# A change to a kernel

A Trainium2 kernel in raw Bass. Each change is traced through the code before it is run; then its result is given, and at the end why.

## The inputs

From the reference program:

~~~python
D_MODEL = 1024
BATCH = 1
SEQ = 1024
DEPTH = 2
GROUP_W = D_MODEL // 4
SSM_HEADS = 4
SSM_HEAD_DIM = GROUP_W // SSM_HEADS
SSM_GROUPS = 2
SSM_STATE = 128
SSM_CONV = 4
SSM_CHUNK = 128
SSM_XBC = GROUP_W + 2 * SSM_GROUPS * SSM_STATE
MLA_HEADS = 4
MLA_NOPE = 64
MLA_ROPE = 32
MLA_V = GROUP_W // MLA_HEADS
MLA_Q_RANK = 256
MLA_KV_RANK = 128
RET_HEADS = 4
RET_DK = 64
RET_DV = GROUP_W // RET_HEADS
RET_CHUNK = 128
NSA_HEADS = 4
NSA_DK = 64
NSA_DV = GROUP_W // NSA_HEADS
NSA_CMP_LEN = 32
NSA_CMP_STRIDE = 16
NSA_CMP_HID = 256
NSA_SLC_LEN = 64
NSA_TOPN = 16
NSA_WIN = 512
D_FF = 4 * D_MODEL
Q_BLOCK = 128
ROPE_THETA = 10000.0
EPS = 1e-5
NEG_INF = -1e30
FORCED_SCORE = 1e9
DEEPNORM_ALPHA = (2.0 * DEPTH) ** 0.25
DEEPNORM_BETA = (8.0 * DEPTH) ** -0.25
D_IN = sum(IN_SPLITS)
kernel_name = 'hybrid_ssd_mla_retention_nsa'
~~~

The reference program's inputs, by name, type and shape:

~~~text
x: float32 [1, 1024, 1024]
ln_emb_g: float32 [1024]
ln_emb_b: float32 [1024]
w_in: float32 [2, 1024, 3120]
conv_w: float32 [2, 4, 768]
conv_b: float32 [2, 768]
dt_bias: float32 [2, 4]
a_log: float32 [2, 4]
d_skip: float32 [2, 4]
ssm_norm_g: float32 [2, 256]
q_norm_g: float32 [2, 256]
w_uq: float32 [2, 256, 384]
kv_norm_g: float32 [2, 128]
w_ukv: float32 [2, 128, 512]
cmp_pe_k: float32 [2, 32, 64]
cmp_w1_k: float32 [2, 2048, 256]
cmp_w2_k: float32 [2, 256, 64]
cmp_pe_v: float32 [2, 32, 64]
cmp_w1_v: float32 [2, 2048, 256]
cmp_w2_v: float32 [2, 256, 64]
w_out: float32 [2, 1024, 1024]
ln1_g: float32 [2, 1024]
ln1_b: float32 [2, 1024]
w_mlp1: float32 [2, 1024, 4096]
w_mlp2: float32 [2, 4096, 1024]
ln2_g: float32 [2, 1024]
ln2_b: float32 [2, 1024]
~~~

## The kernel

This version passes the check below. Parts that the changes do not touch are left out, as marked.

~~~python
from collections import namedtuple
from contextlib import ExitStack, contextmanager
import numpy as np
import concourse.bass as bass
from concourse import mybir
F32 = mybir.dt.float32
F32R = mybir.dt.float32r
ACT = mybir.ActivationFunctionType
ALU = mybir.AluOpType
AX = mybir.AxisListType
P = 128
D = 1024
T = 1024
DEPTH = 2
NT = T // P
KT = D // P
GW = D // 4
H = 4
HD = GW // H
STATE = 128
XBC = GW + 2 * 2 * STATE
CONV = 4
QR, KVR, ROPE, NOPE = 256, 128, 32, 64
QD = NOPE + ROPE
DFF = 4 * D
CMP_LEN, CMP_STRIDE, CMP_HID, WIN = 32, 16, 256, 512
NCMP = (T - CMP_LEN) // CMP_STRIDE + 1
EPS = 1e-5
MASKED = -2.0 ** 100
ALPHA = (2.0 * DEPTH) ** 0.25
SLOPES = [2.0 ** (-8.0 * (h + 1) / H) for h in range(H)]
SPLITS = dict(z=GW, xbc=XBC, dt=H, cq=QR, ckv=KVR, kr=ROPE, rq=GW, rk=GW, rv=GW, rg=GW,
# ... lines 33 to 39 stand in the diff
    def rope(dim):
        inv = f(10000.0) ** (-np.arange(0, dim, 2, dtype=f) / f(dim))
        ang = (tok[:, None] * inv[None, :]).astype(f)
        return np.concatenate([np.cos(ang), np.sin(ang)], 1).astype(f).reshape(NT, P, dim)
    p = np.arange(P)
    log_gamma = np.log1p(-np.exp2(-5.0 - np.arange(H)))
    gamma_chunk = np.exp(P * log_gamma)
    xi = np.exp((p + 1)[:, None] * log_gamma[None])
    scale = HD ** -0.5
    n = np.arange(NCMP + 1)
    qpos = np.arange(T).reshape(NT, P)
    valid = (n * CMP_STRIDE + CMP_LEN - 1 <= qpos[:, :, None]) & (n < NCMP)
    mask_cmp = np.where(valid, 0, MASKED).transpose(1, 0, 2)
    diag, far = (np.where(ok, 0, MASKED) for ok in (p[None, :] <= p[:, None], p[None, :] > p[:, None]))
    slopes = np.array(SLOPES)
    qrows = np.stack([np.broadcast_to(slopes[:, None], (H, NT)), -slopes[:, None] * (np.arange(NT) * P)])
    krows = np.zeros((HD, 3, T))
# ... lines 57 to 61 left out
    pick = np.broadcast_to((np.arange(3 * H)[:, None] % H == np.arange(H))[:, :, None], (3 * H, H, P))
# ... lines 63 to 81 left out
def phase(nc, *names):
    first = min(nc.free_semaphores)
    sems = [nc.alloc_semaphore(n, num=first + i) for i, n in enumerate(names)]
# ... lines 85 to 90 left out
def ordered(eng, sem):
    done = [0]
    def step(instruction):
        done[0] += 1
        instruction.then_inc(sem, 1)
        eng.wait_ge(sem, done[0])
# ... lines 97 to 103 left out
def norm_tiles(nc, c, tag):
    sb = lambda n, shape: c.enter_context(nc.sbuf_tensor(f"{tag}_{n}", shape, F32))
    return Norm(sb("stats", [P, NT, 2, 6]), sb("mv", [P, NT, 2]), sb("var", [P, NT]), sb("rstd", [P, NT]),
                sb("shift", [P, NT]), sb("power", [P, 1]), sb("gain", [P, D]), sb("bias", [P, D]))
def embed(nc, x, gain, bias, h, residual, hi, lo, ident):
    with ExitStack() as c:
# ... lines 110 to 114 left out
        with nc.Block() as block:
# ... lines 116 to 126 left out
            def _(dve):
# ... lines 128 to 135 left out
                def finish(t):
                    dve.wait_ge(s.centred, t + 1)
                    dve.tensor_tensor(h[:, t, :], h[:, t, :], n.gain[:], ALU.mult).then_inc(s.scaled, 1)
                    dve.wait_ge(s.scaled, t + 1)
                    dve.tensor_tensor(h[:, t, :], h[:, t, :], n.bias[:], ALU.add).then_inc(s.normed, 1)
                def lows(t):
                    for half in range(2):
                        g = 2 * t + half
                        dve.wait_ge(s.hi_copied, g + 1)
                        part = slice(4 * half, 4 * half + 4)
                        dve.tensor_tensor(lo[:, part, t * P:(t + 1) * P], tr[:, g % 8, :].rearrange("p (k n) -> p k n", k=4),
                                          hi[:, part, t * P:(t + 1) * P].bitcast(F32), ALU.subtract).then_inc(s.lo_copied, 1)
# ... lines 148 to 170 left out
            def _(act):
# ... lines 172 to 177 left out
                for t in range(NT):
                    act.wait_ge(s.shift_ready, t + 1)
                    act.activation(h[:, t, :], h[:, t, :], ACT.Identity, bias=n.shift[:, t:t + 1],
                                   scale=n.rstd[:, t:t + 1]).then_inc(s.centred, 1)
# ... lines 182 to 199 left out
def dense(nc, l, w, h, residual, hi, lo, hi_at, ident, out_rows):
    w_out, w1, w2 = w["w_out"], w["w_mlp1"], w["w_mlp2"]
    last = out_rows is not None
    store_to = out_rows if last else residual
    with ExitStack() as c:
        n1 = norm_tiles(nc, c, f"norm{l}")
        tr = c.enter_context(nc.psum_tensor(f"dense{l}_tr", [P, 4, 512], F32))
        acc = c.enter_context(nc.psum_tensor(f"dense{l}_acc", [P, 4, 512], F32))
# ... lines 208 to 234 left out
        def low_half(dve, m, half):
            t, part, g = m % NT, slice(4 * half, 4 * half + 4), 2 * m + half
# ... lines 237 to 243 left out
        def centre(act, m):
            t = m % NT
            act.wait_ge(s.shift_ready, m + 1)
            act.activation(h[:, t, :], h[:, t, :], ACT.Identity, bias=n1.shift[:, t:t + 1],
                           scale=n1.rstd[:, t:t + 1]).then_inc(s.centred, 1)
# ... lines 249 to 266 left out
        with ExitStack() as c1:
            sb1 = lambda n, shape, dt=F32R: c1.enter_context(nc.sbuf_tensor(f"out{l}_{n}", shape, dt))
# ... lines 269 to 271 left out
            with nc.Block() as block:
# ... lines 273 to 298 left out
                def _(pe):
# ... lines 300 to 308 left out
                    def products(t, half, k):
                        out, cols = acc[:, (2 * t + half) % 4, :], slice(half * 512, (half + 1) * 512)
# ... lines 311 to 368 left out
                def _(dve):
                    def y_lows(t):
                        for half in range(2):
                            g, part = 2 * t + half, slice(4 * half, 4 * half + 4)
# ... lines 373 to 375 left out
                    def add(t):
                        for half in range(2):
                            m = 2 * t + half
                            part = h[:, t, half * 512:(half + 1) * 512]
# ... lines 380 to 410 left out
        with ExitStack() as c1:
            sb1 = lambda n, shape, dt=F32R: c1.enter_context(nc.sbuf_tensor(f"mlp{l}_{n}", shape, dt))
# ... lines 413 to 606 left out
    for first, end, n in ((COL["cq"], COL["rq"], 2), (COL["nq"], D_IN, 3)):
        cuts = [first + 2 * round((end - first) * i / (2 * n)) for i in range(n + 1)]
        groups += [Group(b - a, [(a, b - a, 0)]) for a, b in zip(cuts, cuts[1:])]
    assert sum(g.width for g in groups) == D_IN
    return groups
def mixers(nc, l, proj, tab, w, ident, hi, lo, y):
# ... lines 613 to 617 left out
    assert max(g.width for g in groups[GR:]) <= GW
# ... lines 619 to 623 left out
    with ExitStack() as c:
        sb = lambda n, shape, dt=F32: c.enter_context(nc.sbuf_tensor(f"{tag}_{n}", shape, dt))
        place = -(-nc.sbuf_base // 32) * 32
# ... lines 627 to 638 left out
        upto, later, mask = sb("upto", [P, P]), sb("later", [P, P]), sb("mask", [P, H, P])
# ... lines 640 to 655 left out
        acc = [c.enter_context(nc.psum_tensor(f"{tag}_acc{i}", [P, 512], F32)) for i in range(3)]
# ... lines 657 to 675 left out
        def chunk_at(unit, first, step, n=NT):
            t, j = divmod(unit - first, step)
            return (t, j) if 0 <= t < n else (None, None)
        with nc.Block() as block:
# ... lines 680 to 894 left out
            def _(act):
# ... lines 896 to 905 left out
                def take_x(ch, half):
# ... lines 907 to 910 left out
                    cols = slice(half * 512, (half + 1) * 512)
                    act.activation(xT[:, ch % 2, CONV - 1 + half * 512:CONV - 1 + (half + 1) * 512], acc[unit % 3][:], ACT.Copy)
                    act.activation(conv[:, ch % 2, cols], acc[unit % 3][:], ACT.Identity, bias=cb[:, ch:ch + 1],
                                   scale=cw[:, ch, CONV - 1:CONV]).then_inc(s.taken, 1)
# ... lines 915 to 1005 left out
            def _(dve):
# ... lines 1007 to 1011 left out
                done = [0]
                def step(i):
                    done[0] += 1
                    i.then_inc(s.dt_step, 1)
                    dve.wait_ge(s.dt_step, done[0])
# ... lines 1017 to 1034 left out
                def sums():
# ... lines 1036 to 1051 left out
                def silu(ch):
                    dve.wait_ge(s.tanh_done, ch + 1)
                    for half in range(2):
                        cols = slice(half * 512, (half + 1) * 512)
# ... lines 1056 to 1125 left out
                def rotate(t):
# ... lines 1127 to 1131 left out
                    if t:
                        dve.wait_ge(s.rotated, 2 * t)
# ... lines 1134 to 1138 left out
                    dve.tensor_tensor(t4[:], x2, cos, ALU.mult).then_inc(s.products, 1)
                    dve.wait_ge(s.products, t + 1)
                    if t >= 2:
                        dve.wait_ge(s.qk_turned, t - 1)
                        dve.wait_ge(s.kv_ready, t - 1)
                    dve.tensor_tensor(qk[:, t % 2, :, 0:HD // 2], t1[:], t2[:], ALU.subtract).then_inc(s.rotated, 1)
                    dve.tensor_tensor(qk[:, t % 2, :, HD // 2:HD], t3[:], t4[:], ALU.add).then_inc(s.rotated, 1)
                    dve.wait_ge(s.rotated, 2 * t + 2)
                    k_here = qk[:, t % 2, H:2 * H, :]
                    dve.tensor_tensor(k_here, k_here, per(kfac[:]), ALU.mult).then_inc(s.k_scaled, 1)
                def retention(t, j):
# ... lines 1150 to 1158 left out
                    elif j == 2:
                        if t < NT - 1:
# ... lines 1161 to 1164 left out
                            for half in range(2):
                                rows = slice(HD * half, HD * (half + 1))
                                for n in range(2):
                                    here = rstate[rows, n, HD * half:HD * (half + 1)]
# ... lines 1169 to 1180 left out
                def retention_mean(t):
# ... lines 1182 to 1184 left out
                    dve.tensor_reduce(rss[:, t % 2, :], off[:], AX.X, ALU.add).then_inc(s.ret_summed, 1)
# ... lines 1186 to 1205 left out
                for unit in range(UT, R0 + RSTEP * (NT + 1)):
# ... lines 1207 to 1216 left out
                    if j is not None:
# ... lines 1218 to 1224 left out
                    if j is not None:
                        retention(t, j)
                    t, j = chunk_at(unit + 2, R0, RSTEP)
                    if j == 0:
                        rotate(t)
def latent(nc, tag, proj, tab, w, ident, y):
# ... lines 1231 to 1237 stand in the diff
            sb1 = lambda n, shape: c1.enter_context(nc.sbuf_tensor(f"{tag}_{n}", shape, F32))
            ps1 = lambda n, shape: c1.enter_context(nc.psum_tensor(f"{tag}_{n}", shape, F32))
            lat = sb1("lat", [P, NT, QR + KVR + ROPE])
            rope = sb1("rope", [P, NT, ROPE])
            wq, wkv = sb1("wq", [P, 2, H * QD]), sb1("wkv", [P, H * (NOPE + HD)])
# ... lines 1243 to 1245 left out
            qt, kt = sb1("qt", [P, NT, H, QD]), sb1("kt", [P, NT, H, QD])
            HR = ROPE // 2
            t1, t2, t3, t4 = (sb1(f"t{i}", [P, NT, H + 1, HR]) for i in range(4))
            pc, pq, pkv = ps1("pc", [P, 2, 512]), ps1("pq", [P, 512]), ps1("pkv", [P, 512])
            pT = ps1("pT", [P, 4, H, P])
# ... lines 1251 to 1257 stand in the diff
                def _(sp):
                    sp.dma_start(lat[:], tokens(proj, COL["cq"], COL["rq"])).then_inc(s.lat_loaded, 16)
                    sp.dma_start(wq[:], w["w_uq"].rearrange("(k p) n -> p k n", p=P)).then_inc(s.loaded, 16)
                    sp.dma_start(wkv[:], w["w_ukv"]).then_inc(s.loaded, 16)
# ... lines 1262 to 1266 left out
                    sp.dma_start(pick[:], tab["t_pick"][0:H]).then_inc(s.loaded, 16)
                @block.gpsimd
                def _(pool):
                    step = ordered(pool, s.pool_step)
                    pool.memset(power[:], -0.5).then_inc(s.power_set, 1)
# ... lines 1272 to 1279 stand in the diff
                    pool.wait_ge(s.power_set, 1)
                    pool.wait_ge(s.meaned, 2)
                    pool.tensor_tensor(rr[:], ss[:], power[:], ALU.pow).then_inc(s.rooted, 1)
                @block.scalar
                def _(act):
# ... lines 1285 to 1289 left out
                    for t in range(NT):
                        act.wait_ge(s.up_ready, t + 1)
                        act.activation(qt[:, t, :, :], pq[:, 0:H * QD].rearrange("p (h d) -> p h d", d=QD),
                                       ACT.Copy).then_inc(s.q_out, 1)
                        act.activation(kt[:, t, :, 0:NOPE], pkv[:].rearrange("p (h d) -> p h d", h=H)[:, :, 0:NOPE],
                                       ACT.Copy).then_inc(s.k_out, 1)
# ... lines 1296 to 1303 stand in the diff
                    dve.wait_ge(s.power_set, 2)
                    for k in range(2):
                        dve.tensor_scalar(wq[:, k, :], wq[:, k, :], gq[:, k:k + 1], None, ALU.mult).then_inc(s.weighted, 1)
                    dve.tensor_scalar(wkv[:], wkv[:], gkv[:, 0:1], None, ALU.mult).then_inc(s.weighted, 1)
# ... lines 1308 to 1326 left out
                    cos = lambda n: rope[:, :, 0:HR].unsqueeze(2).to_broadcast([P, NT, n, HR])
                    sin = lambda n: rope[:, :, HR:ROPE].unsqueeze(2).to_broadcast([P, NT, n, HR])
                    q1, q2 = qt[:, :, :, NOPE:NOPE + HR], qt[:, :, :, NOPE + HR:QD]
                    kr = lat[:, :, QR + KVR:].unsqueeze(2)
                    for src1, src2, a0, n in ((q1, q2, 0, H), (kr[:, :, :, 0:HR], kr[:, :, :, HR:ROPE], H, 1)):
                        dst = slice(a0, a0 + n)
# ... lines 1333 to 1335 left out
                        dve.tensor_tensor(t4[:, :, dst, :], src2, cos(n), ALU.mult).then_inc(s.products, 1)
                    dve.wait_ge(s.products, 2)
                    dve.tensor_tensor(q1, t1[:, :, 0:H, :], t2[:, :, 0:H, :], ALU.subtract).then_inc(s.rotated, 1)
                    dve.tensor_tensor(q2, t3[:, :, 0:H, :], t4[:, :, 0:H, :], ALU.add).then_inc(s.rotated, 1)
                    for h in range(H):
                        dve.tensor_tensor(kt[:, :, h, NOPE:NOPE + HR], t1[:, :, H, :], t2[:, :, H, :], ALU.subtract).then_inc(s.rotated, 1)
# ... lines 1342 to 1349 stand in the diff
                        pe.wait_ge(s.normed, t + 1)
                        if t >= 2:
                            pe.wait_ge(s.c_copied, t - 1)
                        for k in range(3):
                            mm = pe.transpose(pc[:, t % 2, k * P:(k + 1) * P], lat[:, t, k * P:(k + 1) * P], ident[:])
# ... lines 1355 to 1357 left out
                    for t in range(NT):
# ... lines 1359 to 1364 left out
                        pe.matmul(pq[:, 0:H * QD], cT[:, t % 2, 0, :], wq[:, 0, :], start=True, stop=False)
                        pe.matmul(pq[:, 0:H * QD], cT[:, t % 2, 1, :], wq[:, 1, :], start=False, stop=True)
                        pe.matmul(pkv[:], cT[:, t % 2, 2, :], wkv[:], start=True, stop=True).then_inc(s.up_ready, 1)
                    pe.wait_ge(s.rotated, 2 + 2 * H)
                    for t in range(NT):
                        if t >= 2:
                            pe.wait_ge(s.q_copied, t - 1)
                            pe.wait_ge(s.k_copied, t - 1)
                        for h in range(H):
                            pe.transpose(pT[0:QD, 2 * (t % 2), h, :], qt[:, t, h, :], ident[:])
# ... lines 1375 to 1392 stand in the diff
    for i in range(NT):
        for b, br in enumerate(branches):
            tiles = br.tiles(i)
            for part in range(0, len(tiles), 4):
                some = tiles[part:part + 4]
                fit = 1 << ((512 // (len(some) * br.width)).bit_length() - 1)
# ... lines 1399 to 1424 stand in the diff
                pool.memset(parts[:], 3e38).then_inc(s.parts_set, 1)
            @block.tensor
            def _(pe):
                def maxima(which):
# ... lines 1429 to 1497 stand in the diff
                    for i, at in which:
                        b, some, h0, nh, part = pieces[i][at]
# ... lines 1500 to 1551 stand in the diff
    NB = 3
    with ExitStack() as c:
        sb = lambda n, shape, dt=F32: c.enter_context(nc.sbuf_tensor(f"{tag}_{n}", shape, dt))
        off = COL["nq"]
        q1, q2 = sb("q1", [P, H, T], F32R), sb("q2", [P, H, T], F32R)
        widths = [NK, T, T]
        k1, k2, k3 = ([sb(f"k{m}{b}", [P, widths[b]], F32R) for b in range(NB)] for m in (1, 2, 3))
        v = [sb("v0", [NK, HD + 1]), sb("v1", [P, NT, HD + 1]), sb("v2", [P, NT, HD + 1])]
        masks, mask_cmp = sb("masks", [P, 4, P], F32R), sb("mask_cmp", [P, NT, NK], F32R)
        mask_cmp_T = sb("mask_cmp_T", [NK, NT, P], F32R)
        identr, pick = sb("identr", [P, P], F32R), sb("pick", [NB * H, H, P])
        gates = sb("gates", [P, NT, H, 3])
        with ExitStack() as c1:
            sb1 = lambda n, shape: c1.enter_context(nc.sbuf_tensor(f"{tag}_{n}", shape, F32))
            ps1 = lambda n, shape: c1.enter_context(nc.psum_tensor(f"{tag}_{n}", shape, F32))
            raw = sb1("raw", [P, NT, D_IN - off])
            cols = lambda n: raw[:, :, COL[n] - off:COL[n] - off + SPLITS[n]]
# ... lines 1569 to 1583 left out
            with nc.Block() as block:
# ... lines 1585 to 1600 left out
                def _(pool):
                    step = ordered(pool, s.pool_step)
# ... lines 1603 to 1607 left out
                    pool.memset(k3[0][:].bitcast(F32), 0.0).then_inc(s.zeroed, 1)
# ... lines 1609 to 1629 left out
                def _(pe):
                    pe.wait_ge(s.loaded, 176)
                    pe.wait_ge(s.raw_loaded, 16)
                    pe.transpose(ph[:, 0, 0:CMP_LEN], pe_in[:], ident[0:CMP_LEN, 0:CMP_LEN]).then_inc(s.pe_turned, 1)
# ... lines 1634 to 1672 left out
                def _(act):
                    act.wait_ge(s.raw_loaded, 16)
                    act.activation(gates[:].rearrange("p t h b -> p t (h b)"), cols("gate"), ACT.Tanh, scale=0.5).then_inc(s.gate_tanh, 1)
                    for n in range(4):
                        act.wait_ge(s.turned, n + 3)
                        act.activation(k1[1 + n // 2][0:HD, (n % 2) * 512:(n % 2 + 1) * 512],
                                       pk[0:HD, n % 2, :, :].rearrange("p a b -> p (a b)"), ACT.Copy).then_inc(s.k_lo, 1)
                    act.wait_ge(s.half_read, 2)
                    for i in range(2):
                        act.activation(th[:, i, :, :], ph[:, i, 0:P].rearrange("p (a n) -> p a n", a=2)[:, :, 0:NCMP], ACT.Tanh,
                                       scale=0.5).then_inc(s.tanh_ready, 1)
                    for t in range(NT):
                        act.wait_ge(s.q_turned, t + 1)
                        act.activation(q1[0:HD, :, t * P:(t + 1) * P], pq[:, t % 2, :, :], ACT.Copy, scale=float(HD ** -0.5)).then_inc(s.q_hi, 1)
                    act.wait_ge(s.cmp_ready, 1)
                    act.wait_ge(s.zeroed, 1)
                    act.activation(k1[0][0:HD, 0:NCMP], pcmp[:, 0, 0:NCMP], ACT.Copy, scale=0.5).then_inc(s.cmp_hi, 1)
                    act.activation(v[0][0:NCMP, 0:HD], pcmp[0:NCMP, 1, 0:HD], ACT.Copy, scale=0.5)
                @block.vector
                def _(dve):
# ... lines 1693 to 1699 left out
                    for g0 in range(2):
# ... lines 1701 to 1705 left out
                        if g0 == 0:
                            for n in range(4):
                                b, here = 1 + n // 2, slice((n % 2) * 512, (n % 2 + 1) * 512)
                                dve.wait_ge(s.k_lo, n + 1)
                                dve.tensor_tensor(k2[b][HD:P, here], pk[0:HD, n % 2, :, :].rearrange("p a b -> p (a b)"),
                                                  k1[b][0:HD, here].bitcast(F32), ALU.subtract).then_inc(s.kv_copied, 1)
                                dve.sem_inc(s.k_hi, 1)
                    dve.wait_ge(s.zeroed, 1)
                    for b, part in ((1, "vs"), (2, "vw")):
                        dve.tensor_copy(v[b][:, :, 0:HD], cols(part))
                    dve.wait_ge(s.gate_tanh, 1)
                    dve.tensor_scalar(gates[:], gates[:], 0.5, 0.5, ALU.mult, ALU.add).then_inc(s.gated, 1)
                    dve.wait_ge(s.gated, 1)
                    dve.wait_ge(s.loaded, 176)
                    dve.tensor_tensor(gates[:, :, :, 0], gates[:, :, :, 0], any_cmp[:].unsqueeze(2).to_broadcast([P, NT, H]), ALU.mult)
# ... lines 1721 to 1725 left out
                    for t in range(NT):
                        here = slice(t * P, (t + 1) * P)
                        dve.wait_ge(s.q_hi, t + 1)
                        dve.scalar_tensor_tensor(q1[HD:P, :, here], pq[:, t % 2, :, :], HD ** -0.5, q1[0:HD, :, here].bitcast(F32),
                                                 ALU.mult, ALU.subtract).then_inc(s.q_lo, 1)
# ... lines 1731 to 1757 stand in the diff
    with ExitStack() as c:
        ident = c.enter_context(nc.sbuf_tensor("ident", [P, P], F32))
        h = c.enter_context(nc.sbuf_tensor("h", [P, NT, D], F32))
        hi_at = -(-nc.sbuf_base // 32) * 32
        hi = nc.alloc_sbuf_tensor_at("x_hi", [P, KT, T], F32R, offset=hi_at)
        lo = nc.alloc_sbuf_tensor_at("x_lo", [P, KT, T], F32R, offset=hi_at + 4 * KT * T)
        halves = lambda name: nc.sbuf_tensor(f"x_place_{name}", [P, 2, KT, T], F32)
        with phase(nc, "ident_loaded") as s, nc.Block() as block:
            @block.sync
            def _(sp):
                sp.dma_start(ident[:], tab["t_ident"]).then_inc(s.ident_loaded, 16)
                sp.wait_ge(s.ident_loaded, 16)
        with halves("embed"):
            embed(nc, a["x"][0], a["ln_emb_g"], a["ln_emb_b"], h, residual, hi, lo, ident)
        for l in range(DEPTH):
            w = {n: a[n][l] for n in a if n not in ("x", "ln_emb_g", "ln_emb_b")}
            with halves(f"mixers{l}"):
                mixers(nc, l, proj, tab, w, ident, hi, lo, h)
            latent(nc, f"mla{l}", proj, tab, w, ident, h[:, :, GW:2 * GW])
# ... lines 1777 to 1793 left out
~~~

## The check

Each version is built for the chip and then run in the instruction-level simulator with its race detector on. The run must end, and the outputs must be finite and agree with the reference within bounds. A version can fail by a data race, a semaphore race, a deadlock, NaN or inf, wrong values, a read of memory that it has not written, or a refusal by the build. The simulator fills memory that was never written with NaN and refuses most reads of bytes that still belong to an earlier tile.

## Change 1, to the kernel above

~~~diff
--- before.py
+++ after.py
@@ -33,7 +33,8 @@
               nq=GW, kc=HD, vc=HD, ks=HD, vs=HD, kw=HD, vw=HD, gate=3 * H)
 COL = dict(zip(SPLITS, np.cumsum([0] + list(SPLITS.values()))[:-1].tolist()))
 D_IN = sum(SPLITS.values())
-Branch = namedtuple("Branch", "width tiles score mask score_T mask_T values ident m_rows")
+Branch = namedtuple("Branch", "width tiles score mask")
+Sum = namedtuple("Sum", "width need keys first score_T mask_T values dest gate add")
 def shape_tables():
     f = np.float32
     tok = np.arange(T, dtype=f)
@@ -1231,7 +1232,8 @@
     with ExitStack() as c:
         sb = lambda n, shape: c.enter_context(nc.sbuf_tensor(f"{tag}_{n}", shape, F32))
         sbr = lambda n, shape: c.enter_context(nc.sbuf_tensor(f"{tag}_{n}", shape, F32R))
-        qT, kT = sb("qT", [QD + H, H, T]), sb("kT", [QD + H, H, T])
+        qh, kh = sbr("qh", [QD + H, H, T]), sbr("kh", [QD + H, H, T])
+        ql, kl = sbr("ql", [QD, H, T]), sbr("kl", [QD, H, T])
         masks, identr = sbr("masks", [P, 2, P]), sbr("identr", [P, P])
         v, pick = sb("v", [P, NT, H, HD + 1]), sb("pick", [H, H, P])
         with ExitStack() as c1:
@@ -1251,7 +1253,7 @@
             masks_in = sb1("masks_in", [P, 2, P])
             s = c1.enter_context(phase(nc, "lat_loaded", "loaded", "squared", "meaned", "rooted", "power_set", "weighted",
                                        "normed", "c_turned", "c_copied", "up_ready", "q_out", "k_out", "v_out",
-                                       "products", "rotated", "qk_turned", "q_copied", "k_copied", "pool_step"))
+                                       "products", "rotated", "qk_turned", "q_high", "k_high", "q_copied", "k_copied", "pool_step"))
             x = lambda ap, r: ap[:, :, :, r]
             with nc.Block() as block:
                 @block.sync
@@ -1272,8 +1274,7 @@
                     pool.wait_ge(s.power_set, 1)
                     pool.memset(v[:], 1.0).then_inc(s.power_set, 1)
                     pool.wait_ge(s.power_set, 2)
-                    step(pool.memset(qT[QD:QD + H, :, :], 0.0))
-                    step(pool.memset(kT[QD:QD + H, :, :], 1.0))
+                    step(pool.memset(kh[QD:QD + H, :, :].bitcast(F32), 1.0))
                     pool.wait_ge(s.loaded, 112)
                     step(pool.tensor_copy(masks[:], masks_in[:]))
                     step(pool.tensor_copy(identr[:], ident[:]))
@@ -1296,8 +1297,9 @@
                     for t in range(NT):
                         act.wait_ge(s.qk_turned, t + 1)
                         here = slice(t * P, (t + 1) * P)
-                        act.activation(qT[0:QD, :, here], pT[0:QD, 2 * (t % 2), :, :], ACT.Copy,
-                                       scale=float(QD ** -0.5)).then_inc(s.q_copied, 1)
+                        act.activation(qh[0:QD, :, here], pT[0:QD, 2 * (t % 2), :, :], ACT.Copy,
+                                       scale=float(QD ** -0.5)).then_inc(s.q_high, 1)
+                        act.activation(kh[0:QD, :, here], pT[0:QD, 2 * (t % 2) + 1, :, :], ACT.Copy).then_inc(s.k_high, 1)
                 @block.vector
                 def _(dve):
                     dve.wait_ge(s.loaded, 112)
@@ -1342,8 +1344,12 @@
                         dve.tensor_tensor(kt[:, :, h, NOPE + HR:QD], t3[:, :, H, :], t4[:, :, H, :], ALU.add).then_inc(s.rotated, 1)
                     for t in range(NT):
                         here = slice(t * P, (t + 1) * P)
-                        dve.wait_ge(s.qk_turned, t + 1)
-                        dve.tensor_copy(kT[0:QD, :, here], pT[0:QD, 2 * (t % 2) + 1, :, :]).then_inc(s.k_copied, 1)
+                        dve.wait_ge(s.q_high, t + 1)
+                        dve.scalar_tensor_tensor(ql[:, :, here], pT[0:QD, 2 * (t % 2), :, :], QD ** -0.5, qh[0:QD, :, here].bitcast(F32),
+                                                 ALU.mult, ALU.subtract).then_inc(s.q_copied, 1)
+                        dve.wait_ge(s.k_high, t + 1)
+                        dve.tensor_tensor(kl[:, :, here], pT[0:QD, 2 * (t % 2) + 1, :, :], kh[0:QD, :, here].bitcast(F32),
+                                          ALU.subtract).then_inc(s.k_copied, 1)
                 @block.tensor
                 def _(pe):
                     def turn(t):
@@ -1375,18 +1381,20 @@
                             mm = pe.transpose(pT[0:QD, 2 * (t % 2) + 1, h, :], kt[:, t, h, :], ident[:])
                         mm.then_inc(s.qk_turned, 1)
         def score(i, h, a, z):
-            return qT[:, h, i * P:(i + 1) * P], kT[:, h, a * P:(z + 1) * P]
-        def score_T(i, kt, out):
-            here, keys = slice(i * P, (i + 1) * P), slice(kt * P, (kt + 1) * P)
-            passes = []
-            for h in range(H):
-                passes.append((out[:, h, :], kT[:, h, keys], qT[:, h, here], h == 0, True))
-            return passes
-        attend(nc, tag, y, [Branch(
-            P, lambda i: list(range(i + 1)), score, lambda i, kt: masks[:, 0, :] if kt == i else None,
-            score_T, lambda i, kt: masks[:, 1, :] if kt == i else None, lambda kt, h: v[:, kt, h, :], identr,
-            lambda i: qT[QD:QD + H, :, i * P:(i + 1) * P])], ident, pick[:], None)
-def attend(nc, tag, y, branches, ident, pick, gates):
+            return qh[0:QD, h, i * P:(i + 1) * P], kh[0:QD, h, a * P:(z + 1) * P]
+        def head_sum(B, h):
+            first = lambda kt: P * max(0, kt - 4 * B)
+            def score_T(kt, out):
+                keys, queries = slice(kt * P, (kt + 1) * P), slice(4 * P * B + first(kt), 4 * P * (B + 1))
+                return [(out, kh[:, h, keys], qh[:, h, queries]), (out, kl[:, h, keys], qh[0:QD, h, queries]),
+                        (out, kh[0:QD, h, keys], ql[:, h, queries])]
+            mask_T = lambda kt: (slice(first(kt), first(kt) + P), masks[:, 1, :]) if kt >= 4 * B else None
+            return Sum(P, 4 * B + 4, list(range(4 * B + 4)), first, score_T, mask_T, lambda kt: v[:, kt, h, :],
+                       y[:, 4 * B:4 * B + 4, h * HD:(h + 1) * HD], None, False)
+        attend(nc, tag, [Branch(P, lambda i: list(range(i + 1)), score, lambda i, kt: masks[:, 0, :] if kt == i else None)],
+               [head_sum(B, h) for B in range(2) for h in range(H)], lambda i: qh[QD:QD + H, :, i * P:(i + 1) * P],
+               ident, identr, pick[:])
+def attend(nc, tag, branches, sums, m_rows, ident, identr, pick):
     NB = len(branches)
     R = NB * H
     pieces = [[] for _ in range(NT)]
@@ -1399,26 +1407,35 @@
                 for h0 in range(0, H, min(fit, H)):
                     pieces[i].append((b, some, h0, min(fit, H), part // 4))
     piece0 = np.cumsum([0] + [len(p) for p in pieces]).tolist()
-    steps = [(i, b, j, kt) for i in range(NT) for b in range(NB) for j, kt in enumerate(branches[b].tiles(i))]
-    first_step = [min(n for n, step in enumerate(steps) if step[0] == i) for i in range(NT)]
+    steps = [(m, kt) for m, sum_ in enumerate(sums) for kt in sum_.keys]
+    ends = {n: m for n, (m, kt) in enumerate(steps) if kt == sums[m].keys[-1]}
+    first_step = [min(n for n, (m, kt) in enumerate(steps) if sums[m].need > i) for i in range(NT)]
     end = [first - 3 for first in first_step]
     ahead = [i for i in range(NT) if end[i] <= 0]
-    turned_before = {first_step[i] - 2: i for i in range(len(ahead), NT)}
     behind = {n: [] for n in range(len(steps))}
-    for i in range(len(ahead), NT):
-        slots = range(max(0, end[i - 1]), end[i])
-        for m in range(len(pieces[i])):
-            behind[slots[m * len(slots) // len(pieces[i])]].append((i, m))
+    turned_before = {n: [] for n in range(len(steps))}
+    begin = 0
+    for stop in sorted(set(end[len(ahead):])):
+        some = [(i, at) for i in range(NT) if end[i] == stop for at in range(len(pieces[i]))]
+        for n, (i, at) in enumerate(some):
+            slot = begin + n * (stop - begin) // len(some)
+            behind[slot].append((i, at))
+            if at + 1 == len(pieces[i]):
+                turned_before[slot + 2].append(i)
+        begin = stop
+    RING = 4
+    assert len(ahead) <= RING
     with ExitStack() as c:
         sb = lambda n, shape: c.enter_context(nc.sbuf_tensor(f"{tag}_{n}", shape, F32))
         ps = lambda n, shape: c.enter_context(nc.psum_tensor(f"{tag}_{n}", shape, F32))
-        PT = sb("PT", [P, 3, H, P])
-        parts, negm = sb("parts", [P, 2, R, 2]), sb("negm", [P, 2, R])
-        sums, scaled = sb("sums", [P, 2, H]), sb("scaled", [P, 2, H, HD])
-        S, ST = ps("S", [P, 3, 512]), ps("ST", [P, 2, H, P])
-        outp, mT = ps("outp", [P, 2, 512]), ps("mT", [P, 512])
+        PT, sumT = sb("PT", [P, 3, 512]), sb("sumT", [HD + 1, 2, 512])
+        parts, negm = sb("parts", [P, RING, R, 2]), sb("negm", [P, RING, R])
+        rows, scaled = sb("rows", [P, 2, H]), sb("scaled", [P, 2, H, HD])
+        S, ST, VT = ps("S", [P, 2, 512]), ps("ST", [P, 2, 512]), ps("VT", [HD + 1, 2, 512])
+        back, maxT = ps("back", [P, 512]), ps("maxT", [P, 512])
+        out, mT = back[:, 0:H * (HD + 1)].rearrange("p (h d) -> p h d", h=H), maxT[0:R, 0:P]
         s = c.enter_context(phase(nc, "parts_set", "scored", "part_max", "max_ready", "m_turned", "m_placed", "scored_T",
-                                  "exp_ready", "valued", "inverted", "factored", "scaled_ready", "written"))
+                                  "exp_ready", "valued", "sum_copied", "sum_turned", "inverted", "factored", "scaled_ready", "written"))
         with nc.Block() as block:
             @block.gpsimd
             def _(pool):
@@ -1429,69 +1446,86 @@
                     for i, at in which:
                         b, some, h0, nh, part = pieces[i][at]
                         m = piece0[i] + at
-                        if m >= 3:
-                            pe.wait_ge(s.part_max, m - 2)
+                        if m >= 2:
+                            pe.wait_ge(s.part_max, m - 1)
                         br = branches[b]
                         w = len(some) * br.width
                         for h in range(nh):
-                            out = S[:, m % 3, h * w:(h + 1) * w]
+                            here = S[:, m % 2, h * w:(h + 1) * w]
                             masked = [(a, kt) for a, kt in enumerate(some) if br.mask(i, kt) is not None]
-                            mm = pe.matmul(out, *br.score(i, h0 + h, some[0], some[-1]), start=True, stop=True)
+                            mm = pe.matmul(here, *br.score(i, h0 + h, some[0], some[-1]), start=True, stop=True)
                             for a, kt in masked:
-                                mm = pe.matmul(out[:, a * br.width:(a + 1) * br.width], br.ident[:, :], br.mask(i, kt),
+                                mm = pe.matmul(here[:, a * br.width:(a + 1) * br.width], identr[:], br.mask(i, kt),
                                                start=False, stop=True, skip_group_check=True)
                         mm.then_inc(s.scored, 1)
                 def turn_maxima(i):
                     pe.wait_ge(s.max_ready, i + 1)
                     if i:
                         pe.wait_ge(s.m_placed, i)
-                    pe.transpose(mT[0:R, 0:P], negm[:, i % 2, :], ident[:]).then_inc(s.m_turned, 1)
+                    pe.transpose(mT, negm[:, i % RING, :], ident[:]).then_inc(s.m_turned, 1)
                 def score_T(n):
-                    i, b, j, kt = steps[n]
-                    br = branches[b]
-                    pe.wait_ge(s.m_placed, i + 1)
+                    m, kt = steps[n]
+                    q = sums[m]
+                    pe.wait_ge(s.m_placed, q.need)
                     if n >= 2:
                         pe.wait_ge(s.exp_ready, n - 1)
-                    mask = br.mask_T(i, kt)
-                    for out, lhsT, rhs, start, stop in br.score_T(i, kt, ST[0:br.width, n % 2, :, :]):
-                        mm = pe.matmul(out, lhsT, rhs, start=start, stop=stop and mask is None, skip_group_check=True)
+                    mask, w, c0 = q.mask_T(kt), q.width, q.first(kt)
+                    passes = q.score_T(kt, ST[0:w, n % 2, c0:512])
+                    for p, (here, lhsT, rhs) in enumerate(passes):
+                        mm = pe.matmul(here, lhsT, rhs, start=(p == 0), stop=(mask is None and p == len(passes) - 1), skip_group_check=True)
                     if mask is not None:
-                        mm = pe.matmul(ST[0:br.width, n % 2, :, :], br.ident[0:br.width, 0:br.width],
-                                       mask.unsqueeze(1).to_broadcast([br.width, H, P]), start=False, stop=True,
-                                       skip_group_check=True)
+                        cols, rhs = mask
+                        mm = pe.matmul(ST[0:w, n % 2, cols], identr[0:w, 0:w], rhs, start=False, stop=True, skip_group_check=True)
                     mm.then_inc(s.scored_T, 1)
                 def values(n):
-                    i, b, j, kt = steps[n]
-                    br = branches[b]
-                    m = i * NB + b
+                    m, kt = steps[n]
+                    q = sums[m]
+                    c0 = q.first(kt)
                     pe.wait_ge(s.exp_ready, n + 1)
-                    if j == 0 and m >= 2:
-                        pe.wait_ge(s.written, m - 1)
-                    last = len(br.tiles(i)) - 1
-                    for h in range(H):
-                        mm = pe.matmul(outp[:, m % 2, h * (HD + 1):(h + 1) * (HD + 1)], PT[0:br.width, n % 3, h, :],
-                                       br.values(kt, h), start=(j == 0 and h == 0), stop=(j == last), skip_group_check=True)
-                    mm.then_inc(s.valued, 1)
+                    if kt == q.keys[0] and m >= 2:
+                        pe.wait_ge(s.sum_copied, m - 1)
+                    pe.matmul(VT[:, m % 2, c0:512], q.values(kt), PT[0:q.width, n % 3, c0:512], start=(kt == q.keys[0]),
+                              stop=(kt == q.keys[-1]), skip_group_check=True).then_inc(s.valued, 1)
+                def turn_sum(m):
+                    pe.wait_ge(s.sum_copied, m + 1)
+                    if m:
+                        pe.wait_ge(s.written, m)
+                    for j in range(4):
+                        mm = pe.transpose(out[:, j, :], sumT[:, m % 2, j * P:(j + 1) * P], ident[0:HD + 1, 0:HD + 1])
+                    mm.then_inc(s.sum_turned, 1)
                 for i in ahead:
                     maxima([(i, m) for m in range(len(pieces[i]))])
                 for i in ahead:
                     turn_maxima(i)
                 for n in range(len(steps)):
-                    if n in turned_before:
-                        turn_maxima(turned_before[n])
+                    for i in turned_before[n]:
+                        turn_maxima(i)
                     score_T(n)
                     if n:
                         values(n - 1)
+                    if n - 2 in ends:
+                        turn_sum(ends[n - 2])
                     maxima(behind[n])
                 values(len(steps) - 1)
+                for n in (len(steps) - 2, len(steps) - 1):
+                    if n in ends:
+                        turn_sum(ends[n])
             @block.scalar
             def _(act):
-                for n, (i, b, j, kt) in enumerate(steps):
+                def copy_sum(m, n):
+                    act.wait_ge(s.valued, n + 1)
+                    if m >= 2:
+                        act.wait_ge(s.sum_turned, m - 1)
+                    act.activation(sumT[:, m % 2, :], VT[:, m % 2, :], ACT.Copy).then_inc(s.sum_copied, 1)
+                for n, (m, kt) in enumerate(steps):
                     act.wait_ge(s.scored_T, n + 1)
                     if n >= 3:
                         act.wait_ge(s.valued, n - 2)
-                    w = branches[b].width
-                    act.activation(PT[0:w, n % 3, :, :], ST[0:w, n % 2, :, :], ACT.Exp).then_inc(s.exp_ready, 1)
+                    w, c0 = sums[m].width, sums[m].first(kt)
+                    act.activation(PT[0:w, n % 3, c0:512], ST[0:w, n % 2, c0:512], ACT.Exp).then_inc(s.exp_ready, 1)
+                    if n - 1 in ends:
+                        copy_sum(ends[n - 1], n - 1)
+                copy_sum(len(sums) - 1, len(steps) - 1)
             @block.vector
             def _(dve):
                 def maxima(which):
@@ -1500,52 +1534,53 @@
                         m = piece0[i] + at
                         w = len(some) * branches[b].width
                         dve.wait_ge(s.scored, m + 1)
-                        dve.tensor_reduce(parts[:, i % 2, b * H + h0:b * H + h0 + nh, part],
-                                          S[:, m % 3, 0:nh * w].rearrange("p (h k) -> p h k", h=nh), AX.X, ALU.max,
+                        dve.tensor_reduce(parts[:, i % RING, b * H + h0:b * H + h0 + nh, part],
+                                          S[:, m % 2, 0:nh * w].rearrange("p (h k) -> p h k", h=nh), AX.X, ALU.max,
                                           negate=True).then_inc(s.part_max, 1)
                         if m + 1 == piece0[i + 1]:
                             join(i)
                 def join(i):
                     dve.wait_ge(s.part_max, piece0[i + 1])
-                    if i >= 2:
-                        dve.wait_ge(s.m_turned, i - 1)
-                    dve.tensor_reduce(negm[:, i % 2, :], parts[:, i % 2, :, :], AX.X, ALU.min).then_inc(s.max_ready, 1)
+                    if i >= RING:
+                        dve.wait_ge(s.m_turned, i - RING + 1)
+                    dve.tensor_reduce(negm[:, i % RING, :], parts[:, i % RING, :, :], AX.X, ALU.min).then_inc(s.max_ready, 1)
                 def place(i):
                     dve.wait_ge(s.m_turned, i + 1)
-                    dve.tensor_tensor(branches[0].m_rows(i), mT[0:R, 0:P].unsqueeze(1).to_broadcast([R, H, P]), pick,
-                                      ALU.mult).then_inc(s.m_placed, 1)
-                done = np.cumsum([len(branches[b].tiles(i)) for i in range(NT) for b in range(NB)]).tolist()
-                def write(i, b):
-                    m = i * NB + b
-                    dve.wait_ge(s.valued, done[m])
-                    out = outp[:, m % 2, 0:H * (HD + 1)].rearrange("p (h d) -> p h d", h=H)
-                    f = sums[:, m % 2, :]
+                    dve.tensor_tensor(m_rows(i), mT.unsqueeze(1).to_broadcast([R, H, P]), pick, ALU.mult).then_inc(s.m_placed, 1)
+                added, factored = [0], [0]
+                def write(m):
+                    q = sums[m]
+                    f = rows[:, m % 2, :]
+                    dve.wait_ge(s.sum_turned, m + 1)
                     dve.reciprocal(f, out[:, :, HD]).then_inc(s.inverted, 1)
                     dve.wait_ge(s.inverted, m + 1)
-                    if gates is not None:
-                        dve.tensor_tensor(f, f, gates[:, i, :, b], ALU.mult).then_inc(s.factored, 1)
-                        dve.wait_ge(s.factored, m + 1)
+                    if q.gate is not None:
+                        factored[0] += 1
+                        dve.tensor_tensor(f, f, q.gate, ALU.mult).then_inc(s.factored, 1)
+                        dve.wait_ge(s.factored, factored[0])
                     fb = f.unsqueeze(2).to_broadcast([P, H, HD])
-                    here = y[:, i, :].rearrange("p (h d) -> p h d", h=H)
-                    if b == 0:
-                        dve.tensor_tensor(here, out[:, :, 0:HD], fb, ALU.mult).then_inc(s.written, 1)
+                    if not q.add:
+                        dve.tensor_tensor(q.dest, out[:, :, 0:HD], fb, ALU.mult).then_inc(s.written, 1)
                         return
+                    added[0] += 1
                     dve.tensor_tensor(scaled[:, m % 2, :, :], out[:, :, 0:HD], fb, ALU.mult).then_inc(s.scaled_ready, 1)
-                    dve.wait_ge(s.scaled_ready, (NB - 1) * i + b)
+                    dve.wait_ge(s.scaled_ready, added[0])
                     dve.wait_ge(s.written, m)
-                    dve.tensor_tensor(here, here, scaled[:, m % 2, :, :], ALU.add).then_inc(s.written, 1)
+                    dve.tensor_tensor(q.dest, q.dest, scaled[:, m % 2, :, :], ALU.add).then_inc(s.written, 1)
                 dve.wait_ge(s.parts_set, 1)
                 for i in ahead:
                     maxima([(i, m) for m in range(len(pieces[i]))])
                 for i in ahead:
                     place(i)
-                for n, (i, b, j, kt) in enumerate(steps):
-                    if n and steps[n - 1][0:2] != (i, b):
-                        write(*steps[n - 1][0:2])
-                    if n in turned_before:
-                        place(turned_before[n])
+                for n in range(len(steps)):
+                    for i in turned_before[n]:
+                        place(i)
+                    if n - 2 in ends:
+                        write(ends[n - 2])
                     maxima(behind[n])
-                write(NT - 1, NB - 1)
+                for n in (len(steps) - 2, len(steps) - 1):
+                    if n in ends:
+                        write(ends[n])
 def sparse(nc, tag, proj, tab, w, ident, y):
     NG = T // CMP_STRIDE
     NK = NCMP + 1
@@ -1731,27 +1766,28 @@
                     dve.wait_ge(s.cmp_hi, 1)
                     dve.scalar_tensor_tensor(k2[0][HD:P, 0:NCMP], pcmp[:, 0, 0:NCMP], 0.5, k1[0][0:HD, 0:NCMP].bitcast(F32),
                                              ALU.mult, ALU.subtract)
-        def branch(b, width, tiles, mask, mask_T):
-            def score(i, h, a, z):
-                return q2[:, h, i * P:(i + 1) * P], k3[b][:, a * width:(z + 1) * width]
-            def score_T(i, kt, out):
-                here, keys = slice(i * P, (i + 1) * P), slice(kt * width, (kt + 1) * width)
-                return [(out, k2[b][:, keys], q2[:, :, here], True, False),
-                        (out, k1[b][:, keys], q1[:, :, here], False, True)]
-            values = (lambda kt, h: v[0][:]) if b == 0 else (lambda kt, h: v[b][:, kt, :])
-            return Branch(width, tiles, score, mask, score_T, mask_T, values, identr,
-                          lambda i: q2[0:NB * H, :, i * P:(i + 1) * P])
         DIAG, DIAG_T, FAR, FAR_T = (masks[:, n, :] for n in range(4))
         reach = WIN // P
+        score = lambda b: lambda i, h, a, z: (q2[:, h, i * P:(i + 1) * P], k3[b][:, a * widths_of[b]:(z + 1) * widths_of[b]])
+        widths_of = [NK, P, P]
+        windows = [lambda i: [0], lambda i: list(range(i + 1)), lambda i: list(range(max(0, i - reach), i + 1))]
         branches = [
-            branch(0, NK, lambda i: [0], lambda i, kt: mask_cmp[:, i, :], lambda i, kt: mask_cmp_T[:, i, :]),
-            branch(1, P, lambda i: list(range(i + 1)), lambda i, kt: DIAG if kt == i else None,
-                   lambda i, kt: DIAG_T if kt == i else None),
-            branch(2, P, lambda i: list(range(max(0, i - reach), i + 1)),
-                   lambda i, kt: DIAG if kt == i else FAR if kt == i - reach else None,
-                   lambda i, kt: DIAG_T if kt == i else FAR_T if kt == i - reach else None),
+            Branch(NK, windows[0], score(0), lambda i, kt: mask_cmp[:, i, :]),
+            Branch(P, windows[1], score(1), lambda i, kt: DIAG if kt == i else None),
+            Branch(P, windows[2], score(2), lambda i, kt: DIAG if kt == i else FAR if kt == i - reach else None),
         ]
-        attend(nc, tag, y, branches, ident, pick[:], gates)
+        def tile_sum(i, b):
+            here, w = slice(i * P, (i + 1) * P), widths_of[b]
+            def score_T(kt, out):
+                keys = slice(kt * w, (kt + 1) * w)
+                return [(out, k2[b][:, keys], q2[:, :, here]), (out, k1[b][:, keys], q1[:, :, here])]
+            def mask_T(kt):
+                mask = mask_cmp_T[:, i, :] if b == 0 else DIAG_T if kt == i else FAR_T if b == 2 and kt == i - reach else None
+                return None if mask is None else (slice(0, 512), mask.unsqueeze(1).to_broadcast([w, H, P]))
+            return Sum(w, i + 1, windows[b](i), lambda kt: 0, score_T, mask_T, (lambda kt: v[0][:]) if b == 0 else (lambda kt: v[b][:, kt, :]),
+                       y[:, i, :].rearrange("p (h d) -> p h d", h=H), gates[:, i, :, b], b > 0)
+        attend(nc, tag, branches, [tile_sum(i, b) for i in range(NT) for b in range(NB)],
+               lambda i: q2[0:NB * H, :, i * P:(i + 1) * P], ident, identr, pick[:])
 def hybrid_layers(nc, a, tab, out):
     proj = nc.dram_tensor("projections", (T, D_IN), F32).ap()
     residual = nc.dram_tensor("residual", (T, D), F32).ap()
~~~

### Trace

1. Hunks in order.
   - `Branch` loses fields and a `Sum` tuple is added.
   - In `latent`, `qT, kT` become F32R `qh, kh` [100,4,1024] and `ql, kl` [96,4,1024]. Semaphores `q_high, k_high` are added, and the Pool memset of the q rows goes.
   - ACT now copies both high halves and DVE subtracts to get the lows.
   - `score_T` becomes `head_sum`, over four query tiles.
   - In `attend`, a new schedule; PSUM `S` 2 banks, `ST` 2, `VT` 2, `back` 1, `maxT` 1; `RING` = 4; semaphores `sum_copied`, `sum_turned`; the sum is transposed back before `write`.
   - `sparse` builds `tile_sum` objects.

2. PSUM space. `attend` holds 2+2+2+1+1 = 8 banks, as before (3+2+2+1). `latent` phase one holds `pc` 2, `pq`, `pkv`, `pT` 4, which is 8 and unchanged.

3. SBUF space. The new lows add 32 KiB. The printed tensors sum as: `ident` 0.5, `h` 32, q/k 64, `masks` and `identr` 1.5, `v` 8.1, `pick` 2, `lat` 13, `rope` 1, `wq` and `wkv` 5, `qt` and `kt` 24, t1–t4 10, `masks_in` 1 KiB. That is about 162 KiB of roughly 208. Lines 1243–1245 are left out, but tens of KiB remain.

4. Are all rows of `qh` written before a read? Rows 96..99 lost their memset. The maxima now read `qh[0:QD, ...]` only. The first reader of row 96 up is `(out, kh[:, h, keys], qh[:, h, queries])`, behind `pe.wait_ge(s.m_placed, q.need)` with need 4 or 8. `place(i)` writes `qh[QD:QD+H, :, i*P:(i+1)*P]` for every i. Rows 96..99 of `kh` come from the Pool memset through a F32 bitcast, the form `k3[0]` already uses. All bytes have a writer.

5. `pT` hazards. At t=0, PE fills banks 0 and 1, then increments `qk_turned`. ACT reads bank 0 (`q_high`), then bank 1 (`k_high`). DVE waits `q_high` before bank 0 and `k_high` before bank 1, so the two never share a bank. At t=2, PE waits `q_copied` ≥ 1 and `k_copied` ≥ 1, both set by DVE after ACT's reads. The removed DVE wait on `qk_turned` is implied by `q_high` and `k_high`. Each DVE op has one PSUM and one SBUF input, which the Trainium skill allows.

6. Latent schedule. Steps: 4 sums of 4 keys (0..15), 4 of 8 (16..47). `first_step` is 0 four times, then 16; `end` is -3 and 13; `ahead` = [0,1,2,3], so the assertion holds at 4. Pieces for i=4..7 are 5, 6, 8, 8 = 27, in slots n*13//27. Last pieces n=4, 10, 18, 26 land in slots 1, 4, 8, 12 and turn before steps 3, 6, 10, 14, all under 16.

7. Sparse schedule. Steps per tile are 3,5,7,9,11,12,13,14, so `first_step` is 0,3,8,15,24,35,47,60 and `end` is -3,0,5,12,21,32,44,57. `ahead` = [0,1]. For i=2 there are 9 pieces in slots n*5//9; the last is slot 4, turned at 6, before 8. For i=3 the last slot is 5+8*7//9 = 11, turned at 13, before 15. No key exceeds the step range.

8. Maxima rings. `S` has two banks: piece m waits `part_max` ≥ m-1, so piece m-2 has been read. `negm` slot i%4 is rewritten in `join(i)` after `m_turned` ≥ i-3, so transpose i-4 is done. `parts` gets 3e38 everywhere; slots holding a second part are overwritten for every i ≥ 4, and tiles 0..3 never have one, so a stale part cannot survive.

9. Does the PE/ACT/DVE loop deadlock? Take a sum ending at step e.
   - PE issues `values(e)` in iteration e+1.
   - ACT runs exp(e+1), then `copy_sum` waiting `valued` ≥ e+1.
   - PE `turn_sum` follows in iteration e+2 and waits `written` ≥ m, from DVE's `write(m-1)`, placed at or before iteration e+1.
   - DVE `write(m)` is in iteration e+2, before its maxima.
   - With one-step sums, `copy_sum(m)` waits `sum_turned` ≥ m-1, raised by PE at end(m-2)+2 ≤ end(m).

   Every wait points back. Both tails cover steps len-2 and len-1.

10. PSUM and ring reuse. `VT[m % 2]` restarts only after `sum_copied` ≥ m-1, so copy m-2 is finished; ACT reads one bank while PE writes the other. `sumT` is refilled after `sum_turned` ≥ m-1. `back` is rewritten only after `written` ≥ m, which follows DVE's reads of `out`. `PT` slot n%3 waits `valued` ≥ n-2; `ST` waits `exp_ready` ≥ n-1.

11. Partial columns. B=0, kt=3: c0 = 384, and scores, mask, exp and values all use 384:512. The first pass has start=True, and the Trainium skill's page on PSUM says that clears bits across the bank and then sets them on the columns it writes, so later passes and the mask accumulate. `VT` is started with kt=0, c0=0, all 512 columns, so later narrower writes add to set bits. Unstopped columns are no hardware matter, since `last_mm` behaves as 0x0; the calls carry `skip_group_check=True`.

12. Values. Scores are hi·hi + lo·hi + hi·lo, close to fp32. The max row comes from the high halves and is F32R, but a shift common to all keys of a query cancels in the division by column `HD`. Masks cover kt ≥ 4B at `first(kt)`, the diagonal tile; columns before it are skipped as non-causal.

13. Write-out. The latent `out[:, j, :]` indexes query tiles and `dest` is [P,4,64] over tiles 4B..4B+3. In sparse, j is the head, matching columns (h, query). Each dependent DVE op waits `inverted`, `factored[0]`, `scaled_ready` or `written`, and those counts increase by one per use. The b>0 add waits `written` ≥ m, so the b-1 result has landed.

14. Is any operand refused? Transposes take [65,128] with `ident[0:65,0:65]` into [128,65]. The values matmul is [128,65] against [128,cols] ([64,65] against [64,512] in sparse's branch 0), out [65,cols] in one bank. Sparse passes a 2-D out of 512 columns with a 3-D rhs [.,4,128]; element counts agree. The Trainium skill does not say whether the builder insists on equal ranks. This stays a residual risk.

15. Weighing. No race, cycle or unwritten read followed from the lines. The riskiest new access is the reuse of `back`, closed by `pe.wait_ge(s.written, m)`. The 2-D/3-D matmul shapes remain the main uncertainty. The forecast is that the version should pass.

Verdict before the run: it passes the check (chance of passing: 83 in 100).

### Result

The version passed the check. It also gave the right result on a Trainium2 chip.

## Why change 1 passed

A near version failed with a data race:

~~~text
PsumBankConflict: PSUM bank conflict (core 0): DVE READ(mla0_back) and the earlier PE WRITE(mla0_back) both use PSUM bank 7, partitions 0-31, and nothing orders them: the earlier instruction is PE instruction #2747 and engine DVE is only synchronized with PE instructions through #2744.
Prior Instruction I-5212 :  PE Matmult wait:S[m_placed]>=5 out=[dt.float32@mla0_back_set+384:[[512, 4], [1, 128]]] in=[dt.float32@ident_set:[[128, 128], [1, 128]], dt.float32@mla0_negm_set+4:[[16, 128], [1, 4]]] start_tensor_calc=True stop_tensor_calc=True is_transpose=True tile_size=(128, 32) tile_position=(0, 0)  update:S[m_turned]++1
[cut]
~~~

From that version to this one (the hunks that bear on the fault; 2 others are left out):

~~~diff
--- before.py
+++ after.py
@@ -1432,7 +1432,7 @@
         parts, negm = sb("parts", [P, RING, R, 2]), sb("negm", [P, RING, R])
         rows, scaled = sb("rows", [P, 2, H]), sb("scaled", [P, 2, H, HD])
-        S, ST, VT = ps("S", [P, 3, 512]), ps("ST", [P, 2, 512]), ps("VT", [HD + 1, 2, 512])
-        back = ps("back", [P, 512])
-        out, mT = back[:, 0:H * (HD + 1)].rearrange("p (h d) -> p h d", h=H), back[0:R, 512 - P:512]
+        S, ST, VT = ps("S", [P, 2, 512]), ps("ST", [P, 2, 512]), ps("VT", [HD + 1, 2, 512])
+        back, maxT = ps("back", [P, 512]), ps("maxT", [P, 512])
+        out, mT = back[:, 0:H * (HD + 1)].rearrange("p (h d) -> p h d", h=H), maxT[0:R, 0:P]
         s = c.enter_context(phase(nc, "parts_set", "scored", "part_max", "max_ready", "m_turned", "m_placed", "scored_T",
                                   "exp_ready", "valued", "sum_copied", "sum_turned", "inverted", "factored", "scaled_ready", "written"))
~~~

The likeliest break is a bank shared by two unrelated transposes. The near version took `mT` as `back[0:R, 512 - P:512]`, in the bank that holds `out`.

In `latent`, `turn_maxima(5)` waits only for `max_ready` 6 and `m_placed` 5. DVE raises both before `write(0)` at n=5, so nothing keeps PE from writing `mT` while `write(0)` reads `out`.

The message fits. `mla0_back_set+384` is that slice; `m_placed>=5` and `negm_set+4` are i=5 in slot 1. By the printed schedule, `turn_sum(0)` is followed by two maxima matmuls and then this transpose. DVE known through #2744 and a write at #2747 match that. The reading instruction is not printed; likely it is in `write(0)`.

Here `back, maxT = ps("back", [P, 512]), ps("maxT", [P, 512])` separates them. `S` falls from 3 banks to 2, so the total stays 8. `maxT` is rewritten only after `pe.wait_ge(s.m_placed, i)`, and `back` only after `pe.wait_ge(s.written, m)`.

The deciding rule, stated in the Trainium skill and applied by the message to a bank and its partitions: two engines may not be in one PSUM bank and quadrant at once, disjoint columns included.

The trace in hindsight. The forecast was right. Step 10 decides most: its "`back` is rewritten only after `written` ≥ m" holds for `turn_sum`. The trace stops short of the real risk, though. That wait does not cover `turn_maxima`, and the near version still raced. What closes the matter is the separate `maxT`, which step 1 listed as "`maxT` 1" and step 2 counted among the 8 banks, without tracing its reuse. Recounts agree: 27 pieces, turns before steps 3, 6, 10 and 14, sparse first steps up to 60, about 162 KiB. Step 3 rested partly on left-out lines; the result settles that the space fits. It also settles step 14's doubt about a 2-D output with a 3-D operand.

To carry over. When a change puts a second PE output into a PSUM bank that DVE reads, check every PE writer of that bank against every DVE reader, because a wait guarding one writer does not order the other after a read that this wait does not cover, whatever columns they use.
